# A change to a kernel

A Trainium2 kernel in raw Bass. Each change is traced through the code before it is run; then its result is given, and at the end why.

## The inputs

From the reference program:

~~~python
D_MODEL = 1024
BATCH = 1
SEQ = 256
DEPTH = 1
DEC_BATCH = 8
DEC_SEQ = 1
PAST_LEN = 2048
PAGE_SIZE = 128
C_CONF = D_MODEL
CONF_GROUPS = 16
K_CONF = 31
D_INNER = D_MODEL
SSM_HEAD_DIM = 64
N_SSM_HEADS = D_INNER // SSM_HEAD_DIM
N_SSM_GROUPS = 4
D_STATE = 128
K_SSM = 4
CHUNK = 128
CONV_DIM = D_INNER + 2 * N_SSM_GROUPS * D_STATE
D_MIX = C_CONF + D_INNER
IN_COLS = 2 * C_CONF + D_INNER + CONV_DIM + N_SSM_HEADS
N_EXPERT_GROUPS = 4
EXPERTS_PER_GROUP = 4
N_EXPERTS = N_EXPERT_GROUPS * EXPERTS_PER_GROUP
TOP_K = 2
D_FF_EXPERT = D_MODEL // 2
PLE_DIM = 256
EPS = 1e-6
kernel_name = 'hybrid_conv_ssd_hmoe_step'
~~~

The reference program's inputs, by name, type and shape:

~~~text
x_prompt: float32 [1, 256, 1024]
x_sample: float32 [8, 1, 1024]
p_prompt: float32 [1, 1, 256, 256]
p_sample: float32 [1, 8, 1, 256]
state_conf_conv: float32 [1, 8, 30, 1024]
state_ssm_conv: float32 [1, 8, 3, 2048]
state_ssm: float32 [1, 8, 16, 64, 128]
g_mix: float32 [1, 1024]
w_in: float32 [1, 1024, 5136]
conf_dw_w: float32 [1, 31, 1024]
conf_dw_b: float32 [1, 1024]
conf_ln_g: float32 [1, 1024]
conf_ln_b: float32 [1, 1024]
ssm_conv_w: float32 [1, 4, 2048]
ssm_conv_b: float32 [1, 2048]
dt_bias: float32 [1, 16]
a_log: float32 [1, 16]
d_skip: float32 [1, 16]
ssm_norm_g: float32 [1, 1024]
w_out: float32 [1, 2048, 1024]
g_ffn: float32 [1, 1024]
w_rg: float32 [1, 1024, 4]
b_rg: float32 [1, 4]
w_re: float32 [1, 1024, 16]
b_re: float32 [1, 16]
w_gate_e: float32 [1, 16, 1024, 512]
w_up_e: float32 [1, 16, 1024, 512]
w_down_e: float32 [1, 16, 512, 1024]
g_ple: float32 [1, 1024]
w_ple_gate: float32 [1, 1024, 1024]
w_ple: float32 [1, 256, 1024]
g_final: float32 [1024]
~~~

## The kernel

This version passes the check below. Parts that the changes do not touch are left out, as marked.

~~~python
from contextlib import ExitStack
import numpy as np
import concourse.bass as bass
from concourse import mybir
ALU = mybir.AluOpType
ACT = mybir.ActivationFunctionType
AX = mybir.AxisListType
F32 = mybir.dt.float32
I32 = mybir.dt.int32
P = 128
D = 1024
KD = D // P
NPR = 256
NSM = 8
T = NPR + NSM
KC = 31
KS = 4
NH = 16
HD = 64
NG = 4
NX = 16
Q = 128
NE = 16
CAP = 64
MAXQ = -(-T // CAP)
PAIRS = NE // 2
FF = 512
EPS = 1e-6
SLOT = 2048
MIXR = 4
MOER = 12
NWIN = 20
NWOUT = 8
MOE_SLOT = [9, 8, 4, 5, 6, 7, 10, 11, 0, 1, 2, 3]
W_IN_ORDER = [(kind, i) for g in range(4) for kind, i in (("g", g), ("x", 2 * g), ("x", 2 * g + 1))] + \
             [("g", g) for g in range(4, 8)] + [("z", i) for i in range(4)]
NEARLY = 12
AT = {ki: n for n, ki in enumerate(W_IN_ORDER)}
TOK = [(0, 128), (128, 128), (256, 8)]
PRM = {}
_at = 0
# ... lines 42 to 45 left out
NPRM = _at
def build(nc, xT, pT, w_in, w_dt, w_out, w_moe, w_router, b_router, w_pleg, w_ple, params, hparams,
          conf_s, ssm_s, state_s, yT, conf_p_out, ssm_p_out, h_p_out, conf_s_out, ssm_s_out, h_s_out):
    with ExitStack() as ctx:
        def sb(name, shape, dt=F32):
            return ctx.enter_context(nc.sbuf_tensor(name, shape, dt))
        def sem(name):
            return ctx.enter_context(nc.semaphore(name))
# ... lines 54 to 57 left out
        ident = sb("ident", [P, P])
        mean_k = sb("mean_k", [P, P])
        mean_g = sb("mean_g", [P, P])
        causal_w = sb("causal", [P, P + NSM])
        causal = causal_w[:, 0:P]
        ones_r = causal_w[0:NSM, NSM:]
        eps = sb("eps", [P, 1])
        glu = sb("glu", [P, KD, KC - 1 + NPR])
        cat = sb("cat", [P, 2 * KD, T])
        xraw = sb("xraw", [P, NX, KS - 1 + NPR])
        xraw_s = sb("xraw_s", [P, NX, KS, NSM])
        xbc = sb("xbc", [P, NX, T])
        btok = sb("btok", [P, 2, NG, P])
        hst = sb("hst", [P, D])
        cbm = sb("cbm", [P, 2, NG, P])
        mexp = sb("mexp", [P, 2, 4, P])
# ... lines 74 to 79 left out
        hs = sb("hs", [NH, 6, T])
        htok = sb("htok", [P, 6, NH])
        chd = sb("chd", [P, KD, 16])
        dtx = sb("dtx", [P, KD, NSM])
        wdt = sb("wdt", [P, KD, NH])
        scratch = ring[:, MIXR:MOER, :].rearrange("p a b -> p (a b)")
        state = scratch[:, 0:8192].rearrange("p (j b n) -> p j b n", j=KD, b=NSM)
        bdiag = scratch[:, 8192:9216].rearrange("p (b n) -> p b n", b=NSM)
        cdiag = scratch[:, 9216:10240].rearrange("p (b n) -> p b n", b=NSM)
        glu_s = scratch[:, 10240:12224].rearrange("p (j k b) -> p j k b", j=KD, k=KC)
        zs = scratch[:, 12288:12288 + KD * T].rearrange("p (j n) -> p j n", j=KD)
        x0 = xraw[:, :, :].rearrange("p a b -> p (a b)")
        xdt = x0[:, 0:2 * D].rearrange("p (c n) -> p c n", c=2)
        xdec = x0[:, 2 * D:4 * D].rearrange("p (c n) -> p c n", c=2)
        bc_s = x0[:, 0:D]
        dtx_s = mexp[:, :, :, :].rearrange("p a b c -> p (a b c)")
        ddiag = [cbm[:, :, :, :].rearrange("p c g n -> p (c g) n"), btok[:, :, :, :].rearrange("p c g n -> p (c g) n")]
        a0 = xbc[:, :, :].rearrange("p a b -> p (a b)")
        utok = a0[:, 0:3 * D].rearrange("p (t n) -> p t n", t=3)
        sel = a0[:, 3072:3456].rearrange("p (t n) -> p t n", t=3)
# ... lines 100 to 109 left out
        before = c0[:, 896:1024]
        ones = c0[:, 1024:1152]
        r0 = mexp[:, :, :, :].rearrange("p a b c -> p (a b c)")
        def small(at, n):
            return r0[:, at:at + 3 * n].rearrange("p (t n) -> p t n", t=3)
# ... lines 115 to 129 left out
        ps = ctx.enter_context(nc.psum_tensor("ps", [P, 8, 512], F32))
        XT = [2, 3, 5, 6]
        BC = [4, 7]
        SC = [7, 2]
        def par(name, i=0, n=None):
            a, w = PRM[name]
            return prm[:, a + i:a + i + (1 if n is None else n)]
        in_x, in_prm, in_h, in_dt, in_cs, in_ss, in_st, in_wr, in_p = [sem("in_" + n) for n in
            ("x", "prm", "hparams", "wdt", "conf_s", "ssm_s", "state", "router", "ple")]
        consts = sem("consts")
# ... lines 140 to 152 left out
        conv_s_done = sem("conv_s_done")
        xconv_done = sem("xconv_done")
        xbc_ready = sem("xbc_ready")
# ... lines 156 to 168 left out
        xtok_ready = sem("xtok_ready")
# ... lines 170 to 174 left out
        dif_ready = sem("dif_ready")
        exp_ready = sem("exp_ready")
        ea_ready = sem("ea_ready")
# ... lines 178 to 180 left out
        st_ready = sem("st_ready")
        y_ready = sem("y_ready")
        hp_done = sem("hp_done")
        chd_psum = sem("chd_psum")
        chd_ready = sem("chd_ready")
        dtx_ready = sem("dtx_ready")
        ddiag_ready = sem("ddiag_ready")
        toks_psum = sem("toks_psum")
        toks_ready = sem("toks_ready")
        diag_ready = sem("diag_ready")
        cdiag_ready = sem("cdiag_ready")
        outer_psum = sem("outer_psum")
        cbc_psum = sem("cbc_psum")
        snew_ready = sem("snew_ready")
        ttr_done = sem("ttr_done")
        y_s_ready = sem("y_s_ready")
        ycat_ready = sem("ycat_ready")
# ... lines 198 to 203 left out
        out_conf_p, out_ssm_p, out_h_p, out_conf_s, out_ssm_s, out_h_s, out_y = [sem("out_" + n) for n in
            ("conf_p", "ssm_p", "h_p", "conf_s", "ssm_s", "h_s", "y")]
# ... lines 206 to 240 left out
        def _(sp):
            def read(n):
                if n < NWIN:
                    sp.wait_ge(proj_ready, 2 * n + 2)
                else:
                    sp.wait_ge(o_psum, n - NWIN + 1)
            for n in range(NWIN + NWOUT):
                if n >= MIXR:
                    read(n - MIXR)
                src = w_in[n] if n < NWIN else w_out[n - NWIN]
                sp.dma_start(ring[:, n % MIXR, :], src).then_inc(mix_loaded[n % MIXR], 16)
            last_user = {n % MIXR: n for n in range(NWIN + NWOUT)}
            for j in range(MOER):
                s = MOE_SLOT[j]
                if s < MIXR:
                    read(last_user[s])
                elif s >= 10:
                    sp.wait_ge(ycat_ready, 1)
                elif s == 9:
                    sp.wait_ge(out_conf_s, 16)
                    sp.wait_ge(conv_s_done, KD)
                elif s == 8:
                    sp.wait_ge(outer_psum, KD)
                else:
                    sp.wait_ge(out_h_s, 16 * KD)
                    sp.wait_ge(y_s_ready, KD)
                sp.dma_start(ring[:, s, :], w_moe[0, j]).then_inc(moe_loaded[j], 16)
            with sp.Fori(1, PAIRS) as pair:
                for j in range(MOER):
                    sp.wait_ge(moe_used[j], pair)
                    sp.dma_start(ring[:, MOE_SLOT[j], :], w_moe[pair, j]).then_inc(moe_loaded[j], 16)
            sp.wait_ge(routes, 1)
            end = sp.value_load(nsteps[0:1, 0:1], min_val=PAIRS, max_val=PAIRS * MAXQ)
            with sp.If(end > PAIRS):
# ... lines 275 to 279 left out
            for i in range(5):
                sp.wait_ge(moe_used[i], end)
                sp.dma_start(ring[:, MOE_SLOT[i], :], w_pleg[i] if i < 4 else w_ple).then_inc(ple_loaded, 16)
            sp.wait_ge(out_y, 16 * KD)
            for s, n in ((out_conf_p, 1), (out_ssm_p, 1), (out_h_p, 1), (out_conf_s, 1), (out_ssm_s, 1), (out_h_s, KD)):
                sp.wait_ge(s, 16 * n)
        @block.gpsimd
        def _(pool):
            g = nc.gpsimd
            g.memset(ident[:, :], 0.0)
            g.memset(mean_k[:, :], 1.0 / D)
            g.memset(mean_g[:, :], 1.0 / 256)
            g.memset(causal_w[:, :], 1.0)
            g.memset(eps[:, :], EPS)
            g.memset(glu[:, :, 0:KC - 1], 0.0)
            g.memset(xraw[:, :, 0:KS - 1], 0.0).then_inc(pool_self, 1)
            pool.wait_ge(pool_self, 1)
            g.affine_select(out=ident[:, :], in_=ident[:, :], compare_op=ALU.not_equal, fill=1.0, base=0,
                            pattern=[[-1, P]], channel_multiplier=1)
            g.affine_select(out=causal_w[:, :], in_=causal_w[:, :], compare_op=ALU.is_ge, fill=0.0, base=0,
                            pattern=[[1, P + NSM]], channel_multiplier=-1).then_inc(consts, 1)
            pool.dma_start(glu_s[:, :, 0:KC - 1, :], conf_s).then_inc(in_cs, 16)
            pool.dma_start(xraw_s[:, :, 0:KS - 1, :], ssm_s).then_inc(in_ss, 16)
            pool.dma_start(state, state_s).then_inc(in_st, 16)
            def decode(i):
                gr = i // 2
                if i % 2 == 0:
                    if gr:
                        pool.wait_ge(cbc_psum, gr)
                        pool.wait_ge(outer_psum, i)
                    for off, dst, done in ((NG * P, cdiag, cdiag_ready), (0, bdiag, diag_ready)):
                        g.affine_select(out=dst[0:NSM], in_=bc_s[0:NSM, off + gr * P:off + (gr + 1) * P].unsqueeze(1)
                                        .to_broadcast([NSM, NSM, P]), compare_op=ALU.is_equal, fill=0.0, base=0,
                                        pattern=[[-1, NSM], [0, P]], channel_multiplier=1).then_inc(done, 1)
                if i >= 2:
                    pool.wait_ge(outer_psum, i - 1)
                g.affine_select(out=ddiag[i % 2], in_=chd[:, i, 8:16].unsqueeze(2).to_broadcast([P, NSM, P]),
                                compare_op=ALU.is_equal, fill=0.0, base=0, pattern=[[0, NSM], [-1, P]],
                                channel_multiplier=1).then_inc(ddiag_ready, 1)
            pool.wait_ge(in_cs, 16)
            for j in range(KD):
                pool.wait_ge(proj_evac, 2 * AT["g", j] + 2)
                g.tensor_tensor(glu[:, j, KC - 1:], asg[:, 0, j % 2, 0:NPR], asg[:, 1, j % 2, 0:NPR], ALU.mult)
                g.tensor_tensor(glu_s[:, j, KC - 1, :], asg[:, 0, j % 2, NPR:T], asg[:, 1, j % 2, NPR:T],
                                ALU.mult).then_inc(glu_ready, 1)
                if j == 3:
                    pool.wait_ge(proj_evac, 2 * NEARLY)
                    pool.dma_start(ssm_p_out, xraw[:, :, NPR:]).then_inc(out_ssm_p, 16)
                    pool.wait_ge(in_ss, 16)
                    pool.dma_start(ssm_s_out, xraw_s[:, :, 1:, :]).then_inc(out_ssm_s, 16)
            pool.wait_ge(glu_ready, KD)
            pool.dma_start(conf_p_out, glu[:, :, NPR:]).then_inc(out_conf_p, 16)
            pool.dma_start(conf_s_out, glu_s[:, :, 1:, :]).then_inc(out_conf_s, 16)
            pool.wait_ge(hp_done, NG)
            pool.dma_start(h_p_out, hst[:, :]).then_inc(out_h_p, 16)
            pool.wait_ge(toks_ready, 1)
            decode(0)
            for j in range(KD):
                if j + 1 < KD:
                    decode(j + 1)
                pool.wait_ge(snew_ready, j + 1)
                pool.dma_start(h_s_out[:, j], state[:, j]).then_inc(out_h_s, 16)
            pool.wait_ge(m_out_ready, KD)
            pool.wait_ge(out_conf_p, 16)
            pool.dma_start(wr, w_router).then_inc(in_wr, 16)
            pool.dma_start(br, b_router).then_inc(in_wr, 16)
            g.memset(ones, 1.0)
            g.memset(before, 1.0)
# ... lines 348 to 358 left out
        def _(act):
            a = nc.scalar
            n_self = [0]
            def link(ins):
                n_self[0] += 1
                ins.then_inc(act_self, 1)
                act.wait_ge(act_self, n_self[0])
# ... lines 366 to 371 left out
            def inv_root(i, bank, wait_sem, out_sem, n=1):
                act.wait_ge(wait_sem, i)
                act.wait_ge(consts, 1)
                link(a.activation(lnv[:, 0:n, :], ps[:, bank:bank + n, 0:T], ACT.Ln, bias=eps[:, 0:1]))
                a.activation(ps[:, bank:bank + n, 0:T], lnv[:, 0:n, :], ACT.Exp, scale=-0.5).then_inc(out_sem, 1)
                act.wait_ge(out_sem, i)
# ... lines 378 to 386 left out
            def evacuate(s):
                kind, i = W_IN_ORDER[s]
                if kind == "g" and i >= 2:
                    act.wait_ge(glu_ready, i - 1)
                for q in range(2):
                    n = 2 * s + q
                    bank = n % 4 if s < NEARLY else n % 2
                    act.wait_ge(proj_ready, n + 1)
                    if kind == "g":
                        ins = a.activation(asg[:, q, i % 2, :], ps[:, bank, 0:T], ACT.Sigmoid if q else ACT.Copy)
                    elif kind == "x":
                        a.activation(xraw[:, 2 * i + q, KS - 1:], ps[:, bank, 0:NPR], ACT.Copy)
                        ins = a.activation(xraw_s[:, 2 * i + q, KS - 1, :], ps[:, bank, NPR:T], ACT.Copy)
                    else:
                        ins = a.activation(zs[:, 2 * i + q, :], ps[:, bank, 0:T], ACT.Silu)
                    ins.then_inc(proj_evac, 1)
            act.wait_ge(pool_self, 1)
            for s in range(NEARLY):
                evacuate(s)
                if s == 5:
                    act.wait_ge(dt_dve, 1)
                    for c in range(2):
                        a.activation(hs[:, 4, c * Q:(c + 1) * Q], hs[:, 3, c * Q:(c + 1) * Q], ACT.Exp, scale=-1.0,
                                     bias=hs[:, 3, (c + 1) * Q - 1:(c + 1) * Q])
                    a.activation(hs[:, 4, NPR:T], hs[:, 5, NPR:T], ACT.Exp).then_inc(dt_act, 1)
            def exp_of(i):
                act.wait_ge(dif_ready, i + 1)
                a.activation(mexp[:, i % 2, :, :], mexp[:, i % 2, :, :], ACT.Exp).then_inc(exp_ready, 1)
            def exp_carry(i):
                if i > NG:
                    act.wait_ge(y_psum, i)
                a.activation(ea[:, :, :], ps[:, BC[i % 2], :].rearrange("p (r n) -> p r n", r=4), ACT.Exp)\
                    .then_inc(ea_ready, 1)
            def new_state(i):
                act.wait_ge(outer_psum, i + 1)
                a.activation(state[:, i].rearrange("p (a b) n -> p a (b n)", a=2), ps[:, 5:7, :], ACT.Copy)\
                    .then_inc(snew_ready, 1)
            evacuate(NEARLY)
            evacuate(NEARLY + 1)
            for m in range(0, NX, 2):
                act.wait_ge(xconv_done, m // 2 + 1)
                a.activation(xbc[:, m:m + 2, 0:NPR], xbc[:, m:m + 2, 0:NPR], ACT.Silu).then_inc(xbc_ready, 1)
            act.wait_ge(xconv_done, NX // 2 + 1)
            a.activation(xbc[:, :, NPR:T], xbc[:, :, NPR:T], ACT.Silu).then_inc(xbc_ready, 1)
            for c in range(2):
                act.wait_ge(btok_psum, c + 1)
# ... lines 433 to 435 left out
            for i in range(2 * NG):
                if i + 1 < 2 * NG:
                    exp_of(i + 1)
                    if i + 1 >= NG:
                        exp_carry(i + 1)
                if i % 2 == 0:
                    evacuate(NEARLY + 2 + i // 2)
            for i in range(KD):
                new_state(i)
                if i in (1, 4):
                    evacuate(18 if i == 1 else 19)
            act.wait_ge(ln_xc, 1)
            act.wait_ge(out_conf_p, 16)
            a.activation(glu[:, :, 0:T], cat[:, 0:8, :], ACT.Square).then_inc(ln_sq, 1)
# ... lines 450 to 497 left out
        def _(pe):
            mm = nc.tensor.matmul
            tr = nc.tensor.transpose
            def mean_of(x, bank, w, n0=0, n=KD):
                for k in range(n):
                    ins = mm(ps[:, bank, 0:T], w[:, :], x[:, n0 + k, 0:T], start=(k == 0), stop=(k == n - 1))
                return ins
# ... lines 505 to 512 left out
            def project(s):
                pe.wait_ge(mix_loaded[s % MIXR], 16 * (s // MIXR + 1))
                wv = ring[:, s % MIXR, :].rearrange("p (k n) -> p k n", k=KD)
                for q in range(2):
                    n = 2 * s + q
                    if n >= 4:
                        pe.wait_ge(proj_evac, n - 3 if s <= NEARLY else n - 1)
                    for k in range(KD):
                        ins = mm(ps[:, n % (4 if s < NEARLY else 2), 0:T], wv[:, k, q * P:(q + 1) * P], u[:, k, :],
                                 start=(k == 0), stop=(k == KD - 1))
                    ins.then_inc(proj_ready, 1)
            def spread(i):
                c, gr = divmod(i, NG)
                if i < 2:
                    pe.wait_ge(btok_ready, i + 1)
                else:
                    pe.wait_ge(dif_ready, i - 1)
                    if i - 2 >= NG:
                        pe.wait_ge(ea_ready, i - 2 - NG + 1)
                for r in range(4):
                    hd = 4 * gr + r
                    ins = mm(ps[:, BC[i % 2], r * P:(r + 1) * P], ident[0:NH, hd:hd + 1].to_broadcast([NH, P]),
                             hs[:, 3, c * Q:(c + 1) * Q], start=True, stop=True)
                ins.then_inc(bc_psum, 1)
            def item(i):
# ... lines 538 to 552 left out
                        mm(o, hst[:, hd * HD:(hd + 1) * HD], ea[:, r, :], start=False, stop=True)
                mm(ps[:, bank, 256:512], btok[:, c, gr, :], xdec[:, c, gr * 256:(gr + 1) * 256],
                   start=True, stop=True).then_inc(y_psum, 1)
            def decode_rows():
                pe.wait_ge(ea_ready, NG)
                pe.wait_ge(dif_ready, 2 * NG)
                for hd in range(NH):
                    j, q = hd // 2, HD * (hd % 2)
                    ins = mm(ps[q:q + HD, 4, 16 * j:16 * j + 16], ident[0:NH, hd:hd + 1].to_broadcast([NH, HD]),
                             hs[:, 2:6:2, NPR:T], start=True, stop=True)
                ins.then_inc(chd_psum, 1)
                pe.wait_ge(dtx_ready, 1)
                pe.wait_ge(y_ready, 2 * NG)
                for j in range(KD):
                    tr(ps[0:NSM, BC[j // 4], (j % 4) * P:(j % 4 + 1) * P], dtx[:, j, :], ident[:, :])
                for m in range(8):
                    ins = tr(ps[0:NSM, 5 + m // 4, (m % 4) * P:(m % 4 + 1) * P], xbc[:, 8 + m, NPR:T], ident[:, :])
                ins.then_inc(toks_psum, 1)
            def decode(i):
                gr = i // 2
                if i % 2 == 0:
                    pe.wait_ge(cdiag_ready, gr + 1)
                    pe.wait_ge(toks_ready, 1)
                    if gr:
                        pe.wait_ge(y_s_ready, 2 * gr)
                    for hf in range(2):
                        ins = mm(ps[:, BC[hf], :], ones_r, cdiag[0:NSM, 4 * hf:4 * hf + 4, :], start=True,
                                 stop=True)
                    ins.then_inc(cbc_psum, 1)
                    pe.wait_ge(diag_ready, gr + 1)
                if i == 0:
                    pe.wait_ge(in_st, 16)
                else:
                    pe.wait_ge(snew_ready, i)
                pe.wait_ge(ddiag_ready, i + 1)
                for b in range(NSM):
                    o = ps[:, 5 + b // 4, (b % 4) * P:(b % 4 + 1) * P]
                    mm(o, dtx_s[0:NSM, i * P:(i + 1) * P], bdiag[0:NSM, b, :], start=True, stop=False)
                    ins = mm(o, ddiag[i % 2][:, b, :], state[:, i, b, :], start=False, stop=True)
                ins.then_inc(outer_psum, 1)
            for s in range(NEARLY + 2):
                project(s)
            pe.wait_ge(hrow_ready, 1)
            for v, row in enumerate((2, 1, 0)):
                for c in range(2):
                    ins = tr(ps[:, 7, (2 * v + c) * NH:(2 * v + c + 1) * NH], hs[:, row, c * Q:(c + 1) * Q],
                             ident[0:NH, 0:NH])
            ins.then_inc(htok_psum, 1)
            pe.wait_ge(proj_evac, 2 * NEARLY)
            for c in range(2):
                for hf in range(2):
                    for j in range(4):
                        if c == 0:
                            pe.wait_ge(xbc_ready, (4 * hf + j) // 2 + 1)
                        ins = tr(ps[:, XT[2 * c + hf], j * P:(j + 1) * P], xbc[:, 4 * hf + j, c * Q:(c + 1) * Q],
                                 ident[:, :])
# ... lines 609 to 624 left out
            for i in range(2 * NG):
                item(i)
                if i + 2 < 2 * NG:
                    spread(i + 2)
                if i % 2 == 0:
                    project(NEARLY + 2 + i // 2)
            decode_rows()
            for i in range(KD):
                decode(i)
                if i in (1, 4):
                    project(18 if i == 1 else 19)
            pe.wait_ge(conv_done, KD)
            pe.wait_ge(conv_s_done, KD)
            mean_of(cat, 2, mean_k).then_inc(ln_mean, 1)
            pe.wait_ge(ln_sq, 1)
            mean_of(glu, 2, mean_k).then_inc(ln_var, 1)
            pe.wait_ge(gsq_ready, 1)
# ... lines 642 to 683 left out
            def gather():
                for c in range(KD):
                    for t, (_, tn) in enumerate(TOK):
                        ins = mm(ps[:, 5 + c // 4, (c % 4) * P:(c % 4 + 1) * P], utok[0:tn, t, c * P:(c + 1) * P],
                                 sel[0:tn, t, :], start=(t == 0), stop=(t == 2))
                ins.then_inc(xg_psum, 1)
# ... lines 690 to 763 left out
        def _(dve):
            v = nc.vector
            n_self = [0]
            def link(ins):
                n_self[0] += 1
                ins.then_inc(dve_self, 1)
                dve.wait_ge(dve_self, n_self[0])
            def mark(ins):
                n_self[0] += 1
                ins.then_inc(dve_self, 1)
                return n_self[0]
            def normed(out, gain, i, out_sem, wait=True):
                dve.wait_ge(rs_ready, i)
                for j in range(KD):
                    v.scalar_tensor_tensor(out=out[:, j, :], in0=h[:, j, :], scalar=par(gain, j), in1=ps[:, 4, 0:T],
                                           op0=ALU.mult, op1=ALU.mult).then_inc(out_sem, 1)
# ... lines 780 to 782 left out
            X, E, DT, ACS, DEC, A = range(6)
# ... lines 784 to 806 left out
            def decode_conv_x():
                dve.wait_ge(in_ss, 16)
                pr = prod[:, :].rearrange("p (m k b) -> p m k b", m=8, k=KS)
                xw = par("xconv_w", 0, NX * KS).rearrange("p (m k) -> p m k", m=NX)
                for m in (0, 8):
                    link(v.tensor_tensor(pr, xraw_s[:, m:m + 8], xw[:, m:m + 8].unsqueeze(3).to_broadcast([P, 8, KS, NSM]),
                                         ALU.mult))
                    link(v.tensor_reduce(xbc[:, m:m + 8, NPR:T], pr.rearrange("p m k b -> p m b k"), AX.X, ALU.add))
                v.tensor_tensor(xbc[:, :, NPR:T], xbc[:, :, NPR:T],
                                par("xconv_b", 0, NX).unsqueeze(2).to_broadcast([P, NX, NSM]), ALU.add)\
                    .then_inc(xconv_done, 1)
            cw = par("conv_w", 0, KD * KC)
            def decode_conv(j):
                dve.wait_ge(glu_ready, j + 1)
                pr = prod[:, 0:KC * NSM].rearrange("p (k b) -> p k b", k=KC)
                link(v.tensor_tensor(pr, glu_s[:, j], cw[:, j * KC:(j + 1) * KC].unsqueeze(2).to_broadcast([P, KC, NSM]),
                                     ALU.mult))
                link(v.tensor_reduce(cat[:, j, NPR:T], pr.rearrange("p k b -> p b k"), AX.X, ALU.add))
                v.tensor_scalar(cat[:, j, NPR:T], cat[:, j, NPR:T], par("conv_b", j), None, ALU.add)\
                    .then_inc(conv_s_done, 1)
# ... lines 827 to 845 left out
            def conv(j, k0, k1):
                if k0 == 0:
                    dve.wait_ge(glu_ready, j + 1)
                    if j:
                        dve.wait_ge(conv_done, j)
                    if j > 4:
                        dve.wait_ge(conv_s_done, j)
                for k in range(k0, k1):
                    src, w, q = glu[:, j, k:k + NPR], par("conv_w", j * KC + k), k % 2
                    acc = prod[:, :] if q else cat[:, j, 0:NPR]
                    if k < 2:
# ... lines 857 to 872 left out
            for j in range(4):
                decode_conv(j)
                dve.wait_ge(conv_s_done, j + 1)
            dve.wait_ge(dt_act, 5)
            v.tensor_tensor(hs[:, E, 0:NPR], hs[:, DT, 0:NPR], hs[:, DEC, 0:NPR], ALU.mult).then_inc(hrow_ready, 1)
            dve.wait_ge(htok_psum, 1)
            v.tensor_copy(htok[:, :, :], ps[:, 7, 0:6 * NH].rearrange("p (v n) -> p v n", v=6)).then_inc(htok_ready, 1)
            dve.wait_ge(htok_ready, 1)
            dve.wait_ge(out_ssm_p, 16)
            for i in range(4):
# ... lines 883 to 894 left out
            def spread_done(i):
                c, gr = divmod(i, NG)
                dve.wait_ge(exp_ready, i + 1)
                v.tensor_tensor(mexp[:, i % 2, :, :], mexp[:, i % 2, :, :],
                                cbm[:, c, gr, :].unsqueeze(1).to_broadcast([P, 4, P]), ALU.mult).then_inc(m_ready, 1)
                if c == 1:
                    dve.wait_ge(ea_ready, gr + 1)
                    link(v.tensor_copy(cdec[:, :], ea[:, :, P - 1]))
                    v.tensor_tensor(ea[:, :, :], ea[:, :, :],
                                    xbc[:, 12 + gr, Q:2 * Q].unsqueeze(1).to_broadcast([P, 4, P]), ALU.mult)\
                        .then_inc(ce_ready, 1)
# ... lines 906 to 922 left out
            def difference(i):
                c, gr = divmod(i, NG)
                dve.wait_ge(bc_psum, i + 1)
                if i >= 2:
                    dve.wait_ge(y_psum, i - 1)
                for r in range(4):
                    hd = 4 * gr + r
                    ins = v.tensor_scalar(mexp[:, i % 2, r, :], ps[:, BC[i % 2], r * P:(r + 1) * P],
                                          htok[:, 4 + c, hd:hd + 1], 0.0, ALU.add, ALU.min)
                ins.then_inc(dif_ready, 1)
            def decode_rows():
                dve.wait_ge(chd_psum, 1)
                dve.wait_ge(xbc_ready, NX // 2 + 1)
                link(v.tensor_copy(chd[:, :, :], ps[:, 4, 0:128].rearrange("p (j n) -> p j n", j=KD)))
                v.tensor_tensor(dtx[:, :, :], xbc[:, 0:KD, NPR:T], chd[:, :, 0:8], ALU.mult).then_inc(dtx_ready, 1)
                dve.wait_ge(toks_psum, 1)
                for i in range(2):
                    v.tensor_copy(dtx_s[0:NSM, i * 512:(i + 1) * 512], ps[0:NSM, BC[i], :])
                v.tensor_copy(bc_s[0:NSM, :].rearrange("p (a b) -> p a b", a=2), ps[0:NSM, 5:7, :])\
                    .then_inc(toks_ready, 1)
            def decode(i):
                dve.wait_ge(snew_ready, i + 1)
                dve.wait_ge(cbc_psum, i // 2 + 1)
                for b in range(NSM):
                    if i or b:
                        dve.wait_ge(ttr_done, NSM * i + b)
                    v.tensor_tensor_reduce(out=prod[:, 0:P], in0=state[:, i, b, :],
                                           in1=ps[:, BC[b // 4], (b % 4) * P:(b % 4 + 1) * P], scale=1.0, scalar=0.0,
                                           op0=ALU.mult, op1=ALU.add, accum_out=cat[:, 8 + i, NPR + b:NPR + b + 1])\
                        .then_inc(ttr_done, 1)
                dve.wait_ge(ttr_done, NSM * (i + 1))
                v.scalar_tensor_tensor(out=cat[:, 8 + i, NPR:T], in0=xbc[:, i, NPR:T], scalar=par("d_skip", i),
                                       in1=cat[:, 8 + i, NPR:T], op0=ALU.mult, op1=ALU.add).then_inc(y_s_ready, 1)
            dve.wait_ge(xbc_ready, 8)
            difference(0)
            for i in range(2 * NG):
                j = 4 + i // 2
# ... lines 960 to 968 left out
                if i % 2:
                    dve.wait_ge(conv_done, j + 1)
                    decode_conv(j)
            dve.wait_ge(conv_s_done, KD)
            decode_rows()
            for i in range(KD):
                decode(i)
            dve.wait_ge(y_s_ready, KD)
            dve.wait_ge(ln_mean, 1)
            v.tensor_tensor(cat[:, 0:8, :], cat[:, 0:8, :],
                            ps[:, 2, 0:T].unsqueeze(1).to_broadcast([P, KD, T]), ALU.subtract).then_inc(ln_xc, 1)
            dve.wait_ge(proj_evac, 2 * NWIN)
            v.tensor_tensor(cat[:, 8:16, :], cat[:, 8:16, :], zs, ALU.mult).then_inc(ycat_ready, 1)
            dve.wait_ge(ln_rs, 1)
            v.tensor_tensor(cat[:, 0:8, :], cat[:, 0:8, :],
# ... lines 984 to 1004 left out
            def first_of(d, c, low, onehot):
                link(v.tensor_scalar(c, d, 0.0, -8.0, ALU.is_ge, ALU.mult))
                link(v.tensor_tensor(c, c, i4, ALU.add))
                link(v.tensor_reduce(low, c, AX.X, ALU.min))
                link(v.tensor_tensor(onehot, c, b4(low), ALU.is_equal))
# ... lines 1010 to 1057 left out
            def make_sel():
                for t in range(3):
                    ins = v.tensor_scalar(sel[:, t, :], iota_s, gs1[:, t, :], None, ALU.is_equal)
                return ins
            def add_sel():
                for t in range(3):
                    ins = v.scalar_tensor_tensor(out=sel[:, t, :], in0=iota_s, scalar=gs2[:, t, :], in1=sel[:, t, :],
                                                 op0=ALU.is_equal, op1=ALU.add)
                return ins
# ... lines 1067 to 1112 left out
    def feat(a, n):
        a = f(a)
        return np.moveaxis(a.reshape(a.shape[:-1] + (n, P)), (-1, -2), (0, 1))
    def slots(w, k, n):
        w = f(w)
        return w.reshape(k, P, w.shape[1] // n, n).transpose(2, 1, 0, 3).reshape(-1, P, k * n)
# ... lines 1119 to 1149 left out
_OUTS = [("yT", (P, KD, T)), ("conf_p_out", (P, KD, KC - 1)), ("ssm_p_out", (P, NX, KS - 1)), ("h_p_out", (P, D)),
         ("conf_s_out", (P, KD, KC - 1, NSM)), ("ssm_s_out", (P, NX, KS - 1, NSM)), ("h_s_out", (P, KD, NSM, P))]
def kernel(**inputs):
# ... lines 1153 to 1156 left out
    for name, a in _layout(inputs).items():
        arrays[f"in_{name}"] = a
        args[name] = nc.dram_tensor(f"in_{name}", a.shape, F32, kind="ExternalInput").ap()
    for name, shape in _OUTS:
        args[name] = nc.dram_tensor(f"out_{name}", shape, F32, kind="ExternalOutput").ap()
# ... lines 1162 to 1176 left out
~~~

## The check

Each version is built for the chip and then run in the instruction-level simulator with its race detector on. The run must end, and the outputs must be finite and agree with the reference within bounds. A version can fail by a data race, a semaphore race, a deadlock, NaN or inf, wrong values, a read of memory that it has not written, or a refusal by the build. The simulator fills memory that was never written with NaN and refuses most reads of bytes that still belong to an earlier tile.

## Change 1, to the kernel above

~~~diff
--- before.py
+++ after.py
@@ -31,10 +31,11 @@
 MOER = 12
 NWIN = 20
 NWOUT = 8
-MOE_SLOT = [9, 8, 4, 5, 6, 7, 10, 11, 0, 1, 2, 3]
+MOE_SLOT = [8, 4, 5, 6, 7, 9, 10, 11, 0, 1, 2, 3]
 W_IN_ORDER = [(kind, i) for g in range(4) for kind, i in (("g", g), ("x", 2 * g), ("x", 2 * g + 1))] + \
              [("g", g) for g in range(4, 8)] + [("z", i) for i in range(4)]
 NEARLY = 12
+SLOT_AFTER = {0: 14, 2: 15, 4: 16, 5: 17, 6: 18, 7: 19}
 AT = {ki: n for n, ki in enumerate(W_IN_ORDER)}
 TOK = [(0, 128), (128, 128), (256, 8)]
 PRM = {}
@@ -58,9 +59,7 @@
         ident = sb("ident", [P, P])
         mean_k = sb("mean_k", [P, P])
         mean_g = sb("mean_g", [P, P])
-        causal_w = sb("causal", [P, P + NSM])
-        causal = causal_w[:, 0:P]
-        ones_r = causal_w[0:NSM, NSM:]
+        causal = sb("causal", [P, P])[:, :]
         eps = sb("eps", [P, 1])
         glu = sb("glu", [P, KD, KC - 1 + NPR])
         cat = sb("cat", [P, 2 * KD, T])
@@ -84,16 +83,13 @@
         wdt = sb("wdt", [P, KD, NH])
         scratch = ring[:, MIXR:MOER, :].rearrange("p a b -> p (a b)")
         state = scratch[:, 0:8192].rearrange("p (j b n) -> p j b n", j=KD, b=NSM)
-        bdiag = scratch[:, 8192:9216].rearrange("p (b n) -> p b n", b=NSM)
-        cdiag = scratch[:, 9216:10240].rearrange("p (b n) -> p b n", b=NSM)
+        outer = scratch[:, 8192:10240].rearrange("p (q b n) -> p q b n", q=2, b=NSM)
         glu_s = scratch[:, 10240:12224].rearrange("p (j k b) -> p j k b", j=KD, k=KC)
-        zs = scratch[:, 12288:12288 + KD * T].rearrange("p (j n) -> p j n", j=KD)
+        zs = scratch[:, 12224:12224 + KD * T].rearrange("p (j n) -> p j n", j=KD)
+        cbc = scratch[:, 14336:16384].rearrange("p (q b n) -> p q b n", q=2, b=NSM)
         x0 = xraw[:, :, :].rearrange("p a b -> p (a b)")
         xdt = x0[:, 0:2 * D].rearrange("p (c n) -> p c n", c=2)
         xdec = x0[:, 2 * D:4 * D].rearrange("p (c n) -> p c n", c=2)
-        bc_s = x0[:, 0:D]
-        dtx_s = mexp[:, :, :, :].rearrange("p a b c -> p (a b c)")
-        ddiag = [cbm[:, :, :, :].rearrange("p c g n -> p (c g) n"), btok[:, :, :, :].rearrange("p c g n -> p (c g) n")]
         a0 = xbc[:, :, :].rearrange("p a b -> p (a b)")
         utok = a0[:, 0:3 * D].rearrange("p (t n) -> p t n", t=3)
         sel = a0[:, 3072:3456].rearrange("p (t n) -> p t n", t=3)
@@ -181,16 +177,11 @@
         st_ready = sem("st_ready")
         y_ready = sem("y_ready")
         hp_done = sem("hp_done")
-        chd_psum = sem("chd_psum")
-        chd_ready = sem("chd_ready")
         dtx_ready = sem("dtx_ready")
-        ddiag_ready = sem("ddiag_ready")
-        toks_psum = sem("toks_psum")
-        toks_ready = sem("toks_ready")
-        diag_ready = sem("diag_ready")
-        cdiag_ready = sem("cdiag_ready")
-        outer_psum = sem("outer_psum")
+        bbc_psum = sem("bbc_psum")
         cbc_psum = sem("cbc_psum")
+        cbc_ready = sem("cbc_ready")
+        outer_ready = sem("outer_ready")
         snew_ready = sem("snew_ready")
         ttr_done = sem("ttr_done")
         y_s_ready = sem("y_s_ready")
@@ -254,13 +245,12 @@
                 s = MOE_SLOT[j]
                 if s < MIXR:
                     read(last_user[s])
-                elif s >= 10:
+                elif s >= 9:
                     sp.wait_ge(ycat_ready, 1)
-                elif s == 9:
                     sp.wait_ge(out_conf_s, 16)
-                    sp.wait_ge(conv_s_done, KD)
+                    sp.wait_ge(y_s_ready, KD)
                 elif s == 8:
-                    sp.wait_ge(outer_psum, KD)
+                    sp.wait_ge(snew_ready, KD)
                 else:
                     sp.wait_ge(out_h_s, 16 * KD)
                     sp.wait_ge(y_s_ready, KD)
@@ -289,33 +279,23 @@
             g.memset(ident[:, :], 0.0)
             g.memset(mean_k[:, :], 1.0 / D)
             g.memset(mean_g[:, :], 1.0 / 256)
-            g.memset(causal_w[:, :], 1.0)
+            g.memset(causal[:, :], 1.0)
             g.memset(eps[:, :], EPS)
             g.memset(glu[:, :, 0:KC - 1], 0.0)
             g.memset(xraw[:, :, 0:KS - 1], 0.0).then_inc(pool_self, 1)
             pool.wait_ge(pool_self, 1)
             g.affine_select(out=ident[:, :], in_=ident[:, :], compare_op=ALU.not_equal, fill=1.0, base=0,
                             pattern=[[-1, P]], channel_multiplier=1)
-            g.affine_select(out=causal_w[:, :], in_=causal_w[:, :], compare_op=ALU.is_ge, fill=0.0, base=0,
-                            pattern=[[1, P + NSM]], channel_multiplier=-1).then_inc(consts, 1)
+            g.affine_select(out=causal[:, :], in_=causal[:, :], compare_op=ALU.is_ge, fill=0.0, base=0,
+                            pattern=[[1, P]], channel_multiplier=-1).then_inc(consts, 1)
             pool.dma_start(glu_s[:, :, 0:KC - 1, :], conf_s).then_inc(in_cs, 16)
             pool.dma_start(xraw_s[:, :, 0:KS - 1, :], ssm_s).then_inc(in_ss, 16)
             pool.dma_start(state, state_s).then_inc(in_st, 16)
-            def decode(i):
-                gr = i // 2
-                if i % 2 == 0:
-                    if gr:
-                        pool.wait_ge(cbc_psum, gr)
-                        pool.wait_ge(outer_psum, i)
-                    for off, dst, done in ((NG * P, cdiag, cdiag_ready), (0, bdiag, diag_ready)):
-                        g.affine_select(out=dst[0:NSM], in_=bc_s[0:NSM, off + gr * P:off + (gr + 1) * P].unsqueeze(1)
-                                        .to_broadcast([NSM, NSM, P]), compare_op=ALU.is_equal, fill=0.0, base=0,
-                                        pattern=[[-1, NSM], [0, P]], channel_multiplier=1).then_inc(done, 1)
-                if i >= 2:
-                    pool.wait_ge(outer_psum, i - 1)
-                g.affine_select(out=ddiag[i % 2], in_=chd[:, i, 8:16].unsqueeze(2).to_broadcast([P, NSM, P]),
-                                compare_op=ALU.is_equal, fill=0.0, base=0, pattern=[[0, NSM], [-1, P]],
-                                channel_multiplier=1).then_inc(ddiag_ready, 1)
+            def new_states(i):
+                pool.wait_ge(outer_ready, i + 1)
+                g.tensor_tensor(state[:, i], state[:, i], outer[:, i % 2], ALU.add).then_inc(snew_ready, 1)
+                pool.wait_ge(snew_ready, i + 1)
+                pool.dma_start(h_s_out[:, i], state[:, i]).then_inc(out_h_s, 16)
             pool.wait_ge(in_cs, 16)
             for j in range(KD):
                 pool.wait_ge(proj_evac, 2 * AT["g", j] + 2)
@@ -327,18 +307,16 @@
                     pool.dma_start(ssm_p_out, xraw[:, :, NPR:]).then_inc(out_ssm_p, 16)
                     pool.wait_ge(in_ss, 16)
                     pool.dma_start(ssm_s_out, xraw_s[:, :, 1:, :]).then_inc(out_ssm_s, 16)
+                if j == 6:
+                    new_states(0)
+                    new_states(1)
             pool.wait_ge(glu_ready, KD)
             pool.dma_start(conf_p_out, glu[:, :, NPR:]).then_inc(out_conf_p, 16)
             pool.dma_start(conf_s_out, glu_s[:, :, 1:, :]).then_inc(out_conf_s, 16)
+            for i in range(2, KD):
+                new_states(i)
             pool.wait_ge(hp_done, NG)
             pool.dma_start(h_p_out, hst[:, :]).then_inc(out_h_p, 16)
-            pool.wait_ge(toks_ready, 1)
-            decode(0)
-            for j in range(KD):
-                if j + 1 < KD:
-                    decode(j + 1)
-                pool.wait_ge(snew_ready, j + 1)
-                pool.dma_start(h_s_out[:, j], state[:, j]).then_inc(out_h_s, 16)
             pool.wait_ge(m_out_ready, KD)
             pool.wait_ge(out_conf_p, 16)
             pool.dma_start(wr, w_router).then_inc(in_wr, 16)
@@ -417,10 +395,25 @@
                     act.wait_ge(y_psum, i)
                 a.activation(ea[:, :, :], ps[:, BC[i % 2], :].rearrange("p (r n) -> p r n", r=4), ACT.Exp)\
                     .then_inc(ea_ready, 1)
-            def new_state(i):
-                act.wait_ge(outer_psum, i + 1)
-                a.activation(state[:, i].rearrange("p (a b) n -> p a (b n)", a=2), ps[:, 5:7, :], ACT.Copy)\
-                    .then_inc(snew_ready, 1)
+            def decode(i):
+                if i == 0:
+                    act.wait_ge(in_st, 16)
+                    act.wait_ge(dtx_ready, 1)
+                for b in range(NSM):
+                    a.activation(state[:, i, b, :], state[:, i, b, :], ACT.Copy, scale=chd[:, i, 8 + b:9 + b])
+                act.wait_ge(bbc_psum, i // 2 + 1)
+                if i >= 2:
+                    act.wait_ge(snew_ready, i - 1)
+                for b in range(NSM):
+                    ins = a.activation(outer[:, i % 2, b, :], ps[:, 2 + b // 4, (b % 4) * P:(b % 4 + 1) * P], ACT.Copy,
+                                       scale=dtx[:, i, b:b + 1])
+                ins.then_inc(outer_ready, 1)
+            def keep_c(gr):
+                act.wait_ge(cbc_psum, gr + 1)
+                if gr >= 2:
+                    act.wait_ge(y_s_ready, 2 * gr - 2)
+                a.activation(cbc[:, gr % 2].rearrange("p (a b) n -> p a (b n)", a=2), ps[:, 2:4, :], ACT.Copy)\
+                    .then_inc(cbc_ready, 1)
             evacuate(NEARLY)
             evacuate(NEARLY + 1)
             for m in range(0, NX, 2):
@@ -439,11 +432,12 @@
                     if i + 1 >= NG:
                         exp_carry(i + 1)
                 if i % 2 == 0:
-                    evacuate(NEARLY + 2 + i // 2)
-            for i in range(KD):
-                new_state(i)
-                if i in (1, 4):
-                    evacuate(18 if i == 1 else 19)
+                    decode(i)
+                    decode(i + 1)
+                else:
+                    keep_c(i // 2)
+                if i in SLOT_AFTER:
+                    evacuate(SLOT_AFTER[i])
             act.wait_ge(ln_xc, 1)
             act.wait_ge(out_conf_p, 16)
             a.activation(glu[:, :, 0:T], cat[:, 0:8, :], ACT.Square).then_inc(ln_sq, 1)
@@ -553,43 +547,18 @@
                         mm(o, hst[:, hd * HD:(hd + 1) * HD], ea[:, r, :], start=False, stop=True)
                 mm(ps[:, bank, 256:512], btok[:, c, gr, :], xdec[:, c, gr * 256:(gr + 1) * 256],
                    start=True, stop=True).then_inc(y_psum, 1)
-            def decode_rows():
-                pe.wait_ge(ea_ready, NG)
-                pe.wait_ge(dif_ready, 2 * NG)
-                for hd in range(NH):
-                    j, q = hd // 2, HD * (hd % 2)
-                    ins = mm(ps[q:q + HD, 4, 16 * j:16 * j + 16], ident[0:NH, hd:hd + 1].to_broadcast([NH, HD]),
-                             hs[:, 2:6:2, NPR:T], start=True, stop=True)
-                ins.then_inc(chd_psum, 1)
-                pe.wait_ge(dtx_ready, 1)
-                pe.wait_ge(y_ready, 2 * NG)
-                for j in range(KD):
-                    tr(ps[0:NSM, BC[j // 4], (j % 4) * P:(j % 4 + 1) * P], dtx[:, j, :], ident[:, :])
-                for m in range(8):
-                    ins = tr(ps[0:NSM, 5 + m // 4, (m % 4) * P:(m % 4 + 1) * P], xbc[:, 8 + m, NPR:T], ident[:, :])
-                ins.then_inc(toks_psum, 1)
-            def decode(i):
-                gr = i // 2
-                if i % 2 == 0:
-                    pe.wait_ge(cdiag_ready, gr + 1)
-                    pe.wait_ge(toks_ready, 1)
-                    if gr:
-                        pe.wait_ge(y_s_ready, 2 * gr)
-                    for hf in range(2):
-                        ins = mm(ps[:, BC[hf], :], ones_r, cdiag[0:NSM, 4 * hf:4 * hf + 4, :], start=True,
-                                 stop=True)
-                    ins.then_inc(cbc_psum, 1)
-                    pe.wait_ge(diag_ready, gr + 1)
-                if i == 0:
-                    pe.wait_ge(in_st, 16)
+            def spread_rows(m, gr, out_sem):
+                if m == 12:
+                    pe.wait_ge(outer_ready, 2 * gr + 2)
+                elif gr:
+                    pe.wait_ge(cbc_ready, gr)
                 else:
-                    pe.wait_ge(snew_ready, i)
-                pe.wait_ge(ddiag_ready, i + 1)
+                    pe.wait_ge(xtok_ready, 4)
+                    pe.wait_ge(xbc_ready, NX // 2 + 1)
                 for b in range(NSM):
-                    o = ps[:, 5 + b // 4, (b % 4) * P:(b % 4 + 1) * P]
-                    mm(o, dtx_s[0:NSM, i * P:(i + 1) * P], bdiag[0:NSM, b, :], start=True, stop=False)
-                    ins = mm(o, ddiag[i % 2][:, b, :], state[:, i, b, :], start=False, stop=True)
-                ins.then_inc(outer_psum, 1)
+                    ins = mm(ps[:, 2 + b // 4, (b % 4) * P:(b % 4 + 1) * P],
+                             xbc[:, m + gr, NPR + b:NPR + b + 1].to_broadcast([P, P]), ident[:, :], start=True, stop=True)
+                ins.then_inc(out_sem, 1)
             for s in range(NEARLY + 2):
                 project(s)
             pe.wait_ge(hrow_ready, 1)
@@ -597,6 +566,10 @@
                 for c in range(2):
                     ins = tr(ps[:, 7, (2 * v + c) * NH:(2 * v + c + 1) * NH], hs[:, row, c * Q:(c + 1) * Q],
                              ident[0:NH, 0:NH])
+            for hd in range(NH):
+                j, q = hd // 2, HD * (hd % 2)
+                ins = mm(ps[q:q + HD, 7, P + 16 * j:P + 16 * j + 16], ident[0:NH, hd:hd + 1].to_broadcast([NH, HD]),
+                         hs[:, 2:6:2, NPR:T], start=True, stop=True)
             ins.then_inc(htok_psum, 1)
             pe.wait_ge(proj_evac, 2 * NEARLY)
             for c in range(2):
@@ -627,14 +600,14 @@
                 if i + 2 < 2 * NG:
                     spread(i + 2)
                 if i % 2 == 0:
-                    project(NEARLY + 2 + i // 2)
-            decode_rows()
-            for i in range(KD):
-                decode(i)
-                if i in (1, 4):
-                    project(18 if i == 1 else 19)
+                    spread_rows(8, i // 2, bbc_psum)
+                else:
+                    spread_rows(12, i // 2, cbc_psum)
+                if i in SLOT_AFTER:
+                    project(SLOT_AFTER[i])
             pe.wait_ge(conv_done, KD)
             pe.wait_ge(conv_s_done, KD)
+            pe.wait_ge(cbc_ready, NG)
             mean_of(cat, 2, mean_k).then_inc(ln_mean, 1)
             pe.wait_ge(ln_sq, 1)
             mean_of(glu, 2, mean_k).then_inc(ln_var, 1)
@@ -850,6 +823,8 @@
                         dve.wait_ge(conv_done, j)
                     if j > 4:
                         dve.wait_ge(conv_s_done, j)
+                    if j > 5:
+                        dve.wait_ge(y_s_ready, 2 * (j - 5))
                 for k in range(k0, k1):
                     src, w, q = glu[:, j, k:k + NPR], par("conv_w", j * KC + k), k % 2
                     acc = prod[:, :] if q else cat[:, j, 0:NPR]
@@ -876,6 +851,7 @@
             dve.wait_ge(dt_act, 5)
             v.tensor_tensor(hs[:, E, 0:NPR], hs[:, DT, 0:NPR], hs[:, DEC, 0:NPR], ALU.mult).then_inc(hrow_ready, 1)
             dve.wait_ge(htok_psum, 1)
+            v.tensor_copy(chd[:, :, :], ps[:, 7, P:2 * P].rearrange("p (j n) -> p j n", j=KD))
             v.tensor_copy(htok[:, :, :], ps[:, 7, 0:6 * NH].rearrange("p (v n) -> p v n", v=6)).then_inc(htok_ready, 1)
             dve.wait_ge(htok_ready, 1)
             dve.wait_ge(out_ssm_p, 16)
@@ -930,30 +906,21 @@
                     ins = v.tensor_scalar(mexp[:, i % 2, r, :], ps[:, BC[i % 2], r * P:(r + 1) * P],
                                           htok[:, 4 + c, hd:hd + 1], 0.0, ALU.add, ALU.min)
                 ins.then_inc(dif_ready, 1)
-            def decode_rows():
-                dve.wait_ge(chd_psum, 1)
-                dve.wait_ge(xbc_ready, NX // 2 + 1)
-                link(v.tensor_copy(chd[:, :, :], ps[:, 4, 0:128].rearrange("p (j n) -> p j n", j=KD)))
-                v.tensor_tensor(dtx[:, :, :], xbc[:, 0:KD, NPR:T], chd[:, :, 0:8], ALU.mult).then_inc(dtx_ready, 1)
-                dve.wait_ge(toks_psum, 1)
-                for i in range(2):
-                    v.tensor_copy(dtx_s[0:NSM, i * 512:(i + 1) * 512], ps[0:NSM, BC[i], :])
-                v.tensor_copy(bc_s[0:NSM, :].rearrange("p (a b) -> p a b", a=2), ps[0:NSM, 5:7, :])\
-                    .then_inc(toks_ready, 1)
             def decode(i):
                 dve.wait_ge(snew_ready, i + 1)
-                dve.wait_ge(cbc_psum, i // 2 + 1)
+                dve.wait_ge(cbc_ready, i // 2 + 1)
                 for b in range(NSM):
-                    if i or b:
+                    if b:
                         dve.wait_ge(ttr_done, NSM * i + b)
                     v.tensor_tensor_reduce(out=prod[:, 0:P], in0=state[:, i, b, :],
-                                           in1=ps[:, BC[b // 4], (b % 4) * P:(b % 4 + 1) * P], scale=1.0, scalar=0.0,
+                                           in1=cbc[:, i // 2 % 2, b, :], scale=1.0, scalar=0.0,
                                            op0=ALU.mult, op1=ALU.add, accum_out=cat[:, 8 + i, NPR + b:NPR + b + 1])\
                         .then_inc(ttr_done, 1)
                 dve.wait_ge(ttr_done, NSM * (i + 1))
                 v.scalar_tensor_tensor(out=cat[:, 8 + i, NPR:T], in0=xbc[:, i, NPR:T], scalar=par("d_skip", i),
                                        in1=cat[:, 8 + i, NPR:T], op0=ALU.mult, op1=ALU.add).then_inc(y_s_ready, 1)
-            dve.wait_ge(xbc_ready, 8)
+            dve.wait_ge(xbc_ready, NX // 2 + 1)
+            v.tensor_tensor(dtx[:, :, :], xbc[:, 0:KD, NPR:T], chd[:, :, 0:8], ALU.mult).then_inc(dtx_ready, 1)
             difference(0)
             for i in range(2 * NG):
                 j = 4 + i // 2
@@ -969,10 +936,12 @@
                 if i % 2:
                     dve.wait_ge(conv_done, j + 1)
                     decode_conv(j)
-            dve.wait_ge(conv_s_done, KD)
-            decode_rows()
-            for i in range(KD):
-                decode(i)
+                    if i >= 3:
+                        dve.wait_ge(conv_s_done, j + 1)
+                        decode(i - 3)
+                        decode(i - 2)
+            decode(6)
+            decode(7)
             dve.wait_ge(y_s_ready, KD)
             dve.wait_ge(ln_mean, 1)
             v.tensor_tensor(cat[:, 0:8, :], cat[:, 0:8, :],
~~~

### Trace

1. Hunks in order.
   - Constants: `MOE_SLOT` is reordered and `SLOT_AFTER` is new.
   - Buffers: `ones_r` goes. `bdiag`/`cdiag` become `outer`, `zs` moves to 12224, `cbc` is new, and the views `bc_s`, `dtx_s`, `ddiag` go.
   - Semaphores: `bbc_psum`, `cbc_ready`, `outer_ready` are new; seven go.
   - SP: the waits for ring slots 8 to 11 change.
   - Pool: `decode` goes; `new_states` adds on Pool and sends `h_s_out`.
   - ACT: `decode`, `keep_c`, and a new evacuation order.
   - PE: `spread_rows` into banks 2 and 3; the decay rows go to bank 7 columns 128:256.
   - DVE: `chd` copy, early `dtx`, `decode` inside the loop, and a `conv` wait on `y_s_ready`.

2. Space. `scratch` is 8 slots of 2048 = 16384 floats. State ends at 8192, `outer` at 8192+2·1024 = 10240, `glu_s` at 10240+8·31·8 = 12224, `zs` at 12224+8·264 = 14336, `cbc` at 16384. No overlap; SBUF use shrinks by the `causal` columns.

3. Does SP overwrite live scratch? Slot 9 is 10240:12288, so it holds `glu_s` and the first 64 columns of `zs`. Its branch `s >= 9` waits `ycat_ready` 1, `out_conf_s` 16 and `y_s_ready` 8. The removed `conv_s_done` wait is implied: DVE waits `conv_s_done, j + 1` = 8 at i=7, before it issues the `ycat_ready` instruction. Slot 10 is `zs`, closed by `ycat_ready`. Slot 11 is `cbc`, whose last reader is DVE decode(7), closed by `y_s_ready` 8. Slot 8 is `outer`, last read by Pool's eighth add, closed by `snew_ready` 8. Slots 4 to 7 keep their waits. How PE indexes the MoE slots is left out; the SP side uses `MOE_SLOT[j]` throughout.

4. The decay rows. PE writes `ps[q:q+HD, 7, P+16j : P+16j+16]`; the largest end is 256, and `htok` uses columns 0:96. The rhs `hs[:, 2:6:2, NPR:T]` is rows 2 and 4, 16 columns. Row 4's tail comes from ACT under `dt_act`; PE waits `hrow_ready`, which DVE raises after `dt_act` 5. Every group is a single start=True matmul, so clearing the bank's bits loses nothing. DVE copies `chd`, then `htok`, and waits `htok_ready`. The Trainium skill (PSUM page) states that VectorE's queue is strict FIFO, so the later copy's completion covers `chd` for `dtx`. ACT reads `chd` after `dtx_ready`.

5. Could the earlier `xbc_ready` 9 wait on DVE deadlock? ACT gives the ninth after `xconv_done` 9, and passes that point before its btok copies and `exp_of` loop. DVE must therefore have supplied it before it can finish `spread_done(0)`. The call of `decode_conv_x` is left out; nothing printed puts it after the wait.

6. Values in `spread_rows`. lhsT is the column `xbc[:, m+gr, NPR+b]` broadcast to [P,P] and rhs is `ident`, so out[m,n] = xbc[n], the row on every partition. m=8 gives B, m=12 gives C. ACT scales by `dtx[:, i, b:b+1]`, giving dt·x·B, and state by `chd[:, i, 8+b]`, the decay. Channel tiles 2gr and 2gr+1 belong to group gr, matching `bbc_psum, i // 2 + 1`. Scale operands are [P,1] SBUF, which ScalarE accepts. Pool's add touches SBUF only.

7. Banks 2 and 3.
   - gr=0 B: `xtok_ready` 4 covers the XT readers. `SC[1]` is bank 2 as well. Its lines are left out.
   - C rows wait `outer_ready` 2gr+2, so both ACT reads of B are over.
   - B rows for gr=1 wait `cbc_ready` 1, and gr=3 waits 3.
   - `mean_of(cat, 2)` waits `cbc_ready` 4.
   `item`'s own bank is left out too; the removed code waited `y_ready` before using 4, 7, 5 and 6, which is consistent with 5/6 there.

8. `outer` and `state`. decode(2) on ACT waits `snew_ready` 1 before overwriting `outer[0]`; decode(7) waits 6 before `outer[1]`. State scaling on ACT precedes the `outer_ready` increment on the same FIFO engine, and Pool adds after it. DVE and the DMA read after `snew_ready`. `in_st` is waited once by ACT, ahead of all tiles.

9. `cbc`. keep_c(2) rewrites half 0 after `y_s_ready` 2 (decodes 0, 1); keep_c(3) rewrites half 1 after 4 (decodes 2, 3). DVE decode(i) waits `cbc_ready` i//2+1.

10. Deadlock walk.
   - Act i=0: decode(0) needs `bbc_psum` 1, which PE gives before project(14); decode(1); then evacuate(14) needs `glu_ready` 5, from slot 12.
   - Pool j=6 waits `proj_evac` 30, then `outer_ready` 1 and 2, already given.
   - Act i=2: decode(2), (3) need `snew_ready` 1, 2; evacuate(15) needs `glu_ready` 6. Pool j=7 then gets 32.
   - DVE i=3: decode(0), (1) need `snew_ready` 2 and `cbc_ready` 1, from keep_c(0) at Act i=1.
   - Act i=4: decode(4), (5) need `snew_ready` 3, 4, from Pool's loop after j=7. No DVE decode is involved in `snew_ready` 3, 4.
   - Act i=5: keep_c(2) needs `y_s_ready` 2, from DVE i=3. DVE i=5: decode(2), (3) need `snew_ready` 4, `cbc_ready` 2.
   - Act i=7: keep_c(3) needs `cbc_psum` 4 and `y_s_ready` 4. DVE i=7: decode(4), (5) need `snew_ready` 6 and `cbc_ready` 3, from Act i=5. DVE decodes 6 and 7 then need `cbc_ready` 4.
   No cycle appears. Slots 14 to 19 are projected and evacuated in one order on both engines.

11. `prod` on DVE. Decode(i) drops the wait for b=0, but decode(i-1) ends with `ttr_done` 8i. decode(0) follows `conv_s_done` 6. conv(6) waits `y_s_ready` 2 and conv(7) waits 4, matching the decodes at i=3 and i=5. decode_conv(6) follows `conv_done` 7. decode(6) follows decode(5), whose `ttr_done` 48 was waited.

12. Removed PE waits (`ea_ready`, `dif_ready`, `y_ready`). After the loop PE first writes bank 2 only, then waits `ln_sq`; ACT raises that after `ln_xc`, which DVE issues after its whole loop. Banks 4 to 7 are free by then. `zs` is read after `proj_evac` 40. `h_p_out` on Pool now follows `new_states(7)`, which depends on nothing after it.

13. Forecast. No fault follows from the printed lines. The riskiest new access is the B spread into banks 2/3 at i=0, closed for XT by `pe.wait_ge(xtok_ready, 4)`. The bank 2/3 alternation itself is closed by `outer_ready` and `cbc_ready`. The version is expected to pass.

Verdict before the run: it passes the check (chance of passing: 85 in 100).

### Result

The version passed the check.

## Why change 1 passed

A near version failed with a data race:

~~~text
PsumBankConflict: PSUM bank conflict (core 0): PE WRITE(ps) and the earlier Activation READ(ps) both use PSUM bank 2, partitions 0-31, and nothing orders them: the earlier instruction is Activation instruction #223 and engine PE is only synchronized with Activation instructions through #222.
Prior Instruction I-769 : ACT Activation wait:S[y_s_ready]>=4 out=[dt.float32@ring_set+23552:[[24576, 128], [1, 1024]]] in=[dt.float32@ps_set+1024:[[4096, 128], [1, 1024]], 0, 1, 0] func=ActivationFunctionType.Copy  update:S[cbc_ready]++1
[cut]
~~~

From that version to this one:

~~~diff
--- before.py
+++ after.py
@@ -608,4 +608,5 @@
             pe.wait_ge(conv_done, KD)
             pe.wait_ge(conv_s_done, KD)
+            pe.wait_ge(cbc_ready, NG)
             mean_of(cat, 2, mean_k).then_inc(ln_mean, 1)
             pe.wait_ge(ln_sq, 1)
~~~

The easiest place to break is bank 2 after PE's main loop. `keep_c(3)` on ACT still reads `ps[:, 2:4, :]` there, while `mean_of(cat, 2, mean_k)` writes bank 2.

The line that keeps them apart is `pe.wait_ge(cbc_ready, NG)`. With NG = 4, it needs the increment of the fourth `keep_c`.

The near version lacks only that line. Its message names the ACT Copy with `wait:S[y_s_ready]>=4`. That is gr = 3, since 2·3 − 2 = 4. The source `ps_set+1024` is bank 2, and the output offset 23552 is 8192 + 14336 + 1024, the second half of `cbc`. The PE write is likely the first matmul of that `mean_of`.

The other waits do not cover the read. `conv_s_done` reaches 8 in `decode_conv(7)`, before DVE's `decode(6)`, the first to wait for `cbc_ready` 4. `project(19)` waits for `proj_evac` 37 and 38, so only through `evacuate(18)`, which ACT issues before `keep_c(3)`. That is likely instruction #222.

The rule comes from the message and the PSUM page: two engines on one bank and quadrant must be ordered. The page says overlap raises `PSUM_COLLISION` on the chip and readers mostly get wrong data. Neither version was run on a chip.

The trace in hindsight. The forecast was right. Step 7 decided it, in one clause: "`mean_of(cat, 2)` waits `cbc_ready` 4". The near run shows that this wait is needed, though step 13 named the first B spread as riskiest instead.

One false detail is in step 7: "the removed code waited `y_ready` before using 4, 7, 5 and 6". The removed `decode_rows` wrote bank 4 for `chd_psum` after `ea_ready` and `dif_ready`, before its `y_ready` wait. So that hint about `item`'s banks holds for 7, 5 and 6 only. Step 1 miscounts as well: eight semaphores go, not seven (`chd_psum`, `chd_ready`, `ddiag_ready`, `toks_psum`, `toks_ready`, `diag_ready`, `cdiag_ready`, `outer_psum`); nothing later rests on that count.

Steps 5 and 7 rested partly on left-out lines: the call of `decode_conv_x` and `item`'s bank. The pass settles these doubts for the simulator only.

To carry over. When a change moves one engine's PSUM reads into banks that another engine reuses after a loop, check that the reuse waits for the last read's own semaphore or for what a later compute instruction or explicit drain of the reading engine signals, directly or through other engines; a count signalled before that read does not cover it.
